# A change to a kernel

A Trainium2 kernel in Tile. Each change is traced through the code before it is run; then its result is given, and at the end why.

## The inputs

From the reference program:

~~~python
D_MODEL = 1024
BATCH = 1
SEQ = 512
DEPTH = 1
DEC_BATCH = 8
DEC_SEQ = 4
PAST_LEN = 4096
PAGE_SIZE = 128
N_ATT_HEADS = 4
QK_DIM = 64
V_DIM = 2 * QK_DIM
ATT_WIDTH = N_ATT_HEADS * V_DIM
GMLP_WIDTH = D_MODEL - ATT_WIDTH
N_GMLP_GROUPS = 4
GMLP_GROUP_CH = GMLP_WIDTH // N_GMLP_GROUPS
GMLP_CHUNK = 128
MIX_WIDTH = ATT_WIDTH + GMLP_WIDTH
Q_COLS = N_ATT_HEADS * 2 * QK_DIM
IN_COLS = 2 * Q_COLS + ATT_WIDTH + 2 * GMLP_WIDTH
D_FF = 4 * D_MODEL
Q_BLOCK = 128
EPS = 1e-6
kernel_name = "hymba_diffattn_chunkgmlp_decode_step"
_first_inputs = setup_inputs
_narrow_inputs = setup_inputs
~~~

The reference program's inputs, by name, type and shape:

~~~text
x_prompt: float32 [1, 512, 1024]
x_sample: float32 [8, 4, 1024]
cache_k: float32 [1, 320, 128, 4, 2, 64]
cache_v: float32 [1, 320, 128, 4, 128]
page_table: int32 [8, 32]
norm_mix: float32 [1, 1024]
w_in: float32 [1, 1024, 2560]
q_gain: float32 [1, 64]
k_gain: float32 [1, 64]
lambda_q1: float32 [1, 64]
lambda_k1: float32 [1, 64]
lambda_q2: float32 [1, 64]
lambda_k2: float32 [1, 64]
subln_gain: float32 [1, 128]
gv_gain: float32 [1, 4, 128]
w_spatial: float32 [1, 4, 128, 128]
b_spatial: float32 [1, 4, 128]
w_out: float32 [1, 1024, 1024]
norm_ffn: float32 [1, 1024]
w_up: float32 [1, 1024, 4096]
w_down: float32 [1, 4096, 1024]
~~~

## The kernel

This version passes the check below. Parts that the changes do not touch are left out, as marked.

~~~python
from contextlib import ExitStack
import concourse.bass as bass
import concourse.tile as tile
from concourse import mybir
from concourse._compat import with_exitstack
from concourse.masks import make_identity
F32 = mybir.dt.float32
F32R = mybir.dt.float32r
I32 = mybir.dt.int32
ACTF = mybir.ActivationFunctionType
ALU = mybir.AluOpType
AX = mybir.AxisListType
# ... lines 13 to 15 left out
T = TP + TS
H = 4
NB = 8
NCH = 64
EPS = 1e-6
SCALE = 0.125
LAM_INIT = 0.2
NEG = -1.0e30
G1 = 4
# ... lines 25 to 30 stand in the diff
    tc: tile.TileContext,
    x_prompt, x_sample, cache_k, cache_v, page_table, norm_mix, w_in,
    q_gain, k_gain, lambda_q1, lambda_k1, lambda_q2, lambda_k2,
    subln_gain, gv_gain, w_spatial, b_spatial, w_out, norm_ffn, w_up, w_down,
    y_prompt, y_sample, k_prompt, v_prompt, k_sample, v_sample, gv_sample,
):
    nc = tc.nc
    V, A, PE, G, SP = nc.vector, nc.scalar, nc.tensor, nc.gpsimd, nc.sync
    xp = x_prompt.rearrange("b (n p) d -> p (b n) d", p=128)
    xs_d = x_sample.rearrange("b t d -> (b t) d")
# ... lines 41 to 48 left out
    kp = k_prompt.rearrange("a b (n p) h c d -> p (a b n) (h c d)", p=128)
    vp = v_prompt.rearrange("a b (n p) h d -> p (a b n) (h d)", p=128)
    kso = k_sample.rearrange("a b t h c d -> (a b t) (h c d)")
    vso = v_sample.rearrange("a b t h d -> (a b t) (h d)")
    gso = gv_sample.rearrange("a b t w -> (a b t) w")
    const = ctx.enter_context(tc.tile_pool(name="const", bufs=1))
# ... lines 55 to 74 stand in the diff
        return ap.unsqueeze(1).to_broadcast([n, k, ap.shape[-1]])
    Thi = big.tile([128, 8, T], F32R, name="Thi")
    Tlo = big.tile([128, 8, T], F32R, name="Tlo")
    R = [big.tile([128, 4 * T], F32, tag=f"r{i}", name=f"r{i}") for i in range(4)]
    qT = R[0][:, 0:2048].rearrange("p (h t) -> p h t", h=4)
    gv = R[1][:, 0:2048].rearrange("p (n c) -> p n c", n=4)
    kT = R[1][:, 0:2048].rearrange("p (h t) -> p h t", h=4)
    vN = R[2][:, 0:2048].rearrange("p (n c) -> p n c", n=4)
    mix = R[3][:, 0:2048].rearrange("p (n c) -> p n c", n=4)
    hN = []
    acc = [R[2 + m // 4][:, (m % 4) * T:(m % 4) * T + T] for m in range(8)]
    ahi = []
    alo = []
    idt = const.tile([128, 128], F32, name="idt")
# ... lines 89 to 92 left out
    strip = const.tile([128, 2, 60], F32, name="strip")
    selb = [const.tile([128, 64], F32, name=f"selb{i}") for i in range(2)]
    mpb = const.tile([128, 4], F32, name="mpb")
    mh = const.tile([128, 4], F32, name="mh")
    maskn = const.tile([64, 32], F32, name="maskn")
    bdm = const.tile([32, 32], F32, name="bdm")
    pf = const.tile([128, 8], F32, name="pf")
    idxK = const.tile([128, NCH], I32, name="idxK")
    idxV = const.tile([128, NCH, 4], I32, name="idxV")
    gcol = const.tile([128, 32], F32, name="gcol")
    bhalf = const.tile([128, 4], F32, name="bhalf")
    wT = const.tile([128, 4, 128], F32, name="wT")
    wTs = const.tile([32, 4, 32], F32, name="wTs")
    bsr = const.tile([32, 20], F32, name="bsr")
    qg = const.tile([128, 64], F32, name="qg")
# ... lines 108 to 117 stand in the diff
    kTs = smp.tile([128, 4, 32], F32, name="kTs")
    mixs = smp.tile([32, 512], F32, name="mixs")
    gvs = smp.tile([32, 512], F32, tag="gvs", name="gvs")
    On = smp.tile([64, 512], F32, name="On")
    oacc = smp.tile([64, 512], F32, name="oacc")
    ml = smp.tile([64, 32], F32, name="ml")
    WL = []
    for c0 in (0, 256, 2048, 2304, 1536, 1792, 512, 768, 1024, 1280):
        for hf in range(2):
            WL.append(wi[:, 4 * hf:4 * hf + 4, c0:c0 + 256])
    def add_wo():
        for c0 in range(0, 1024, 256):
            for hf in range(2):
                WL.append(wo[:, 4 * hf:4 * hf + 4, c0:c0 + 256])
# ... lines 132 to 140 left out
    for g in range(G1):
        if g == G1 - 1:
            seq.append(("wos", 0))
            add_wo()
        seq.append(("prompt", g))
        add_group(g)
    ex = list(range(G1))
    for g in range(G1, NG):
        if ex:
            seq.append(("sample", ex[0]))
            add_group(ex.pop(0))
        seq.append(("joint", g))
        add_group(g)
    raws = {}
    cvt = {}
    st = {"raw": 0, "cv": 0, "use": 0}
# ... lines 157 to 163 stand in the diff
    def w_conv():
        i = st["cv"]
        if i < len(WL):
            raw = raws.pop(i)
            hi = wp.tile([128, 4, 256], F32R, tag="wh", name="wh")
            lo = wp.tile([128, 4, 256], F32R, tag="wl", name="wl")
            A.copy(out=hi, in_=raw)
            V.tensor_tensor(out=lo, in0=raw, in1=hi, op=ALU.subtract)
            cvt[i] = (hi, lo)
            st["cv"] += 1
            w_issue()
    def w_get():
# ... lines 176 to 240 stand in the diff
    def packed(hiw, low, kts, ps, first, last):
        for i, (a, b) in enumerate(kts):
# ... lines 243 to 282 stand in the diff
        make_identity(nc, idt)
        G.iota(F[:, 1].rearrange("p (a b) -> p a b", b=32), pattern=[[1, 4], [0, 32]], **kw)
        G.iota(F[:, 2].rearrange("p (a b) -> p a b", b=8), pattern=[[0, 16], [1, 8]], **kw)
        G.iota(F[:, 3].rearrange("p (a b c) -> p a b c", b=4, c=8), pattern=[[0, 4], [1, 4], [0, 8]], **kw)
        G.iota(F[:, 4].rearrange("p (a b c) -> p a b c", b=8, c=4), pattern=[[0, 4], [1, 8], [0, 4]], **kw)
        G.iota(F[:, 5], pattern=[[1, 128]], **kw)
        G.iota(F[:, 6].rearrange("p (a b) -> p a b", b=4), pattern=[[0, 32], [1, 4]], **kw)
        G.memset(strip, 0.0)
        G.memset(ones, 1.0)
        G.memset(causal, 0.0)
        G.affine_select(out=causal, in_=causal, pattern=[[-1, 128]], compare_op=ALU.is_ge, fill=NEG, base=0,
                        channel_multiplier=1)
        ss = rms_scale([xs], 32)
        V.scalar_tensor_tensor(out=xs, in0=xs, scalar=ss[:32, 0:1], in1=gm[0:32], op0=ALU.mult, op1=ALU.mult)
        ps = dt_()
        for k in range(8):
            PE.transpose(ps[:, 32 * k:32 * k + 32], xs[:, 128 * k:128 * k + 128], idt[:32, :32])
        pack(ps[:, 0:256].rearrange("p (k t) -> p k t", k=8), 8)
        for half in range(2):
            ps = dt_()
            n = 4 if half == 0 else 1
            for i in range(n):
                PE.transpose(ps[:, 128 * i:128 * i + 128], F[:, 4 * half + i], idt)
            V.tensor_copy(out=pf[:, 4 * half:4 * half + n], in_=ps.rearrange("p (f m) -> p f m", f=4)[:, 0:n, 0])
        f32_, fq, f8, fpb, fb4 = (pf[:, i:i + 1] for i in range(5))
        for q in range(4):
            V.tensor_scalar(out=idxK[32 * q:32 * q + 32, :], in0=ptb[32 * q:32 * q + 32, :, q], scalar1=32.0,
                            scalar2=pf[32 * q:32 * q + 32, 0:1], op0=ALU.mult, op1=ALU.add)
        vc = st_()
        V.scalar_tensor_tensor(out=vc[:, 0:1], in0=f32_, scalar=4.0, in1=fq, op0=ALU.mult, op1=ALU.add)
# ... lines 313 to 320 stand in the diff
        V.tensor_scalar(out=mh, in0=F[:, 5, 0:4], scalar1=fq, scalar2=None, op0=ALU.is_equal)
        V.tensor_scalar(out=strip[:, :, 28:32], in0=F[:, 2, 0:8].rearrange("p (c t) -> p c t", c=2), scalar1=f8,
                        scalar2=None, op0=ALU.is_equal)
        V.tensor_scalar(out=Em, in0=F[:, 6, 0:32], scalar1=pf[:, 7:8], scalar2=None, op0=ALU.is_equal)
        V.tensor_scalar(out=bdm, in0=F[0:32, 4, 0:32], scalar1=pf[0:32, 4:5], scalar2=None, op0=ALU.is_equal)
        V.tensor_scalar(out=maskn, in0=F[0:64, 4, 0:32], scalar1=pf[0:64, 4:5], scalar2=None, op0=ALU.is_equal)
        V.scalar_tensor_tensor(out=maskn, in0=F[0:64, 5, 0:32], scalar=pf[0:64, 0:1], in1=maskn, op0=ALU.is_le,
                               op1=ALU.mult)
        V.tensor_scalar(out=maskn, in0=maskn, scalar1=-1.0, scalar2=-NEG, op0=ALU.add, op1=ALU.mult)
        return xt, gm, gsrc, lt, wsn
    def setup2(gsrc, lt, wsn):
        ps = dt_()
        PE.transpose(ps[:, 0:32], gsrc[0:32, 0:128], idt[:32, :32])
        V.tensor_copy(out=gcol, in_=ps[:, 0:32])
        V.tensor_scalar(out=bhalf, in0=gcol[:, 16:20], scalar1=0.5, scalar2=None, op0=ALU.mult)
        V.tensor_scalar(out=sg, in0=sg, scalar1=1.0 - LAM_INIT, scalar2=None, op0=ALU.mult)
        V.tensor_tensor(out=lt[:, 0:128], in0=lt[:, 0:128], in1=lt[:, 128:256], op=ALU.mult)
        e = st_()
        V.tensor_reduce(out=e[:, 0:2], in_=lt[:, 0:128].rearrange("p (a d) -> p a d", a=2), axis=AX.X, op=ALU.add)
        A.activation(out=e[:, 0:2], in_=e[:, 0:2], func=ACTF.Exp)
        V.scalar_tensor_tensor(out=neglam, in0=e[:, 1:2], scalar=-LAM_INIT, in1=e[:, 0:1], op0=ALU.add,
                               op1=ALU.subtract)
        V.memset(lamsgn[0:32], 1.0)
        V.tensor_copy(out=lamsgn[32:64], in_=neglam[32:64])
        ps = dt_()
        for g in range(4):
            PE.transpose(ps[:, 128 * g:128 * g + 128], wsn[:, 128 * g:128 * g + 128], idt)
        A.activation(out=wT.rearrange("p g t -> p (g t)"), in_=ps, func=ACTF.Copy, scale=0.5)
        G.affine_select(out=wT, in_=wT, pattern=[[0, 4], [1, 128]], compare_op=ALU.is_ge, fill=0.0, base=0,
                        channel_multiplier=-1)
        er = st_()
        wsr = zt_()
        V.tensor_copy(out=wsr[:, 0:16].rearrange("p (g t) -> p g t", g=4), in_=wT[:, :, 0:4])
        V.tensor_copy(out=wsr[:, 16:20], in_=bhalf)
        ps = dt_()
        mm(ps[0:32, 0:20], Em, wsr[:, 0:20], True, True)
        V.tensor_copy(out=bsr, in_=ps[0:32, 0:20])
        for g in range(4):
            V.tensor_tensor(out=wTs[:, g].rearrange("p (b t) -> p b t", b=8),
                            in0=bc(bsr[:, 4 * g:4 * g + 4], 32, 8),
                            in1=bdm.rearrange("p (b t) -> p b t", b=8), op=ALU.mult)
# ... lines 362 to 367 left out
    Ob = {}
    aux = {}
    def gK(n):
        if n < NCH:
            t = kvp.tile([128, 2048], F32, tag="kraw", name="kraw", bufs=2)
# ... lines 373 to 381 stand in the diff
                vr[n, q] = t
    def k_tr(n):
        m, jj = divmod(n, 2)
        if jj == 0:
# ... lines 386 to 393 stand in the diff
                    out=t[32 * q:32 * q + 32].rearrange("p (h x e) m -> p h x e m", x=2, e=2)[:, :, c, :, 8 * q + 4 * c:8 * q + 4 * c + 4],
                    in_=qT4.rearrange("p (h x e) m -> p h x e m", x=2, e=2)[:, :, c, :, 4 * b:4 * b + 4])
    def scores(m):
        b, pj = divmod(m, 4)
        if pj == 0:
            qz_fill(b)
        if pj % 2 == 0:
            Sb[b, pj // 2] = psx.tile([128, 512], F32, tag="S", name="S", bufs=2)
        S = Sb[b, pj // 2]
        kt = ktp.pop(m)
# ... lines 404 to 410 stand in the diff
            V.tensor_reduce(out=a[:, k:k + 1], in_=Sb[b, k], axis=AX.X, op=ALU.max)
        V.tensor_tensor(out=a[:, 0:1], in0=a[:, 0:1], in1=a[:, 1:2], op=ALU.max)
        V.tensor_scalar(out=a[:, 4:8], in0=mpb, scalar1=a[:, 0:1], scalar2=None, op0=ALU.mult)
        aux[b] = a
    def sm2(b):
        a = aux.pop(b)
        ps = dt_()
        mm(ps[:, 0:4], Rm, a[:, 4:8], True, True)
        mc = smp.tile([128, 4], F32, tag="mc", name="mc", bufs=2)
        V.tensor_reduce(out=mc[:, 0:1], in_=ps[:, 0:4], axis=AX.X, op=ALU.max)
        V.tensor_scalar(out=mc[:, 1:2], in0=mc[:, 0:1], scalar1=-SCALE, scalar2=None, op0=ALU.mult)
        P = kvp.tile([128, 1024], F32, tag="pp", name="P")
        for k in range(2):
            A.activation(out=P[:, 512 * k:512 * k + 512], in_=Sb.pop((b, k)), func=ACTF.Exp, bias=mc[:, 1:2],
                         scale=SCALE, accum_out=mc[:, 2 + k:3 + k])
        V.tensor_tensor(out=mc[:, 2:3], in0=mc[:, 2:3], in1=mc[:, 3:4], op=ALU.add)
        lm = smp.tile([128, 8], F32, tag="lm", name="lm", bufs=2)
        V.tensor_scalar(out=lm[:, 0:4], in0=mh, scalar1=mc[:, 2:3], scalar2=None, op0=ALU.mult)
        V.tensor_scalar(out=lm[:, 4:8], in0=mh, scalar1=mc[:, 0:1], scalar2=0.25, op0=ALU.mult, op1=ALU.mult)
        Pt[b] = P
        aux[b] = lm
    def ptr(b, k):
        if k == 0:
            PTt[b] = kvp.tile([128, 8, 4, 4, 8], F32, tag="ptt", name="PT")
        ps = dt_()
        for i in range(4):
            n = 4 * k + i
            PE.transpose(ps[:, 128 * i:128 * i + 128], Pt[b][:, 128 * n:128 * n + 128], idt)
        pv = ps.rearrange("p (n h q x) -> p n h q x", n=4, h=4, q=4)
        for i in range(4):
            dst = PTt[b][:, 4 * k + i].rearrange("p q h x -> p h q x")
            if i % 2:
                A.copy(out=dst, in_=pv[:, i])
            else:
                V.tensor_copy(out=dst, in_=pv[:, i])
    def av(n):
        b, j = divmod(n, 8)
        if j == 0:
# ... lines 449 to 454 stand in the diff
                        in0=Ob.pop(b).rearrange("p (h d) -> p h d", h=4),
# ... lines 456 to 462 stand in the diff
        ps = dt_()
        mm(ps[0:64, :], sel, om[:, 0:512], True, True)
        ps2 = dt_()
        mm(ps2[0:64, 0:8], sel, lm, True, True)
        if b == 0:
            V.tensor_copy(out=oacc, in_=ps[0:64, :])
            V.tensor_copy(out=ml[:, 0:8], in_=ps2[0:64, 0:8])
        else:
            V.tensor_tensor(out=oacc, in0=oacc, in1=ps[0:64, :], op=ALU.add)
            V.tensor_tensor(out=ml[:, 0:8], in0=ml[:, 0:8], in1=ps2[0:64, 0:8], op=ALU.add)
    micro = []
    for n in range(NCH + LAG + 1):
        a, c = [], []
        if n >= 2 and n % 2 == 0 and n <= NCH:
            a.append((scores, (n // 2 - 1,)))
# ... lines 478 to 489 stand in the diff
                a.append((fin1, (m // 8,)))
                c.append((fin2, (m // 8,)))
        if n >= 8 and n % 8 == 1 and n < NCH + 8:
            a.append((ptr, ((n - 9) // 8, 0)))
            c.append((ptr, ((n - 9) // 8, 1)))
        if n < NCH:
            c.append((k_tr, (n,)))
        if n >= 8 and n % 8 == 0 and n <= NCH:
            c.append((sm2, (n // 8 - 1,)))
        d = 0.5 if (n < LAG or n >= NCH) else 1.0
        micro.append((d / 2, a))
        micro.append((d / 2, c))
    kv = {"i": 0, "t": 0.0, "on": False, "q": False}
    TAU = [5.0]
    def pump(dt):
        if not kv["on"]:
            return
        kv["t"] += dt
        while kv["i"] < len(micro) and kv["t"] >= micro[kv["i"]][0] * TAU[0]:
            w, fs = micro[kv["i"]]
            if not kv["q"] and any(f is scores for f, _ in fs):
                kv["t"] = w * TAU[0]
                break
            kv["t"] -= w * TAU[0]
# ... lines 514 to 534 stand in the diff
        V.tensor_tensor(out=Tlo[:, k0:k0 + 4, 128 * t:128 * t + 128], in0=psv, in1=hi, op=ALU.subtract)
    def optB(ps, t, hiw, low, half):
        tok = slice(128 * t, 128 * t + 128)
        for b in range(4):
            k = 4 * half + b
            mm(ps, Thi[:, k, tok], hiw[:, b, :], half == 0 and b == 0, False)
            mm(ps, Thi[:, k, tok], low[:, b, :], False, False)
            mm(ps, Tlo[:, k, tok], hiw[:, b, :], False, half == 1 and b == 3)
    def tr_pair(zn, n, dst, scale):
        ps = dt_()
        for j in range(2):
            PE.transpose(ps[:, 128 * j:128 * j + n], zn[:n, 128 * j:128 * j + 128], idt[:n, :n])
        psv = ps[:, 0:256].rearrange("p (j t) -> p j t", j=2)[:, :, 0:n]
        if scale is None:
# ... lines 549 to 654 stand in the diff
        ps = dt_()
        psv = ps[0:64, 0:128].rearrange("p (h s) -> p h s", h=4)
        for c in range(2):
            for h in range(4):
                mm(psv[32 * c:32 * c + 32, h, :], qTs[64 * c:64 * c + 64, h, :], kTs[64 * c:64 * c + 64, h, :], True, True)
        pn = tt_()
        pv = pn[0:64, 0:128].rearrange("p (h s) -> p h s", h=4)
        V.tensor_tensor(out=pv, in0=psv, in1=bc(maskn, 64, 4), op=ALU.add)
        V.tensor_reduce(out=ml[:, 8:12], in_=pv, axis=AX.X, op=ALU.max)
        V.tensor_tensor(out=pv, in0=pv, in1=ml[:, 8:12].unsqueeze(2).to_broadcast([64, 4, 32]), op=ALU.subtract)
        A.activation(out=pn[0:64, 0:128], in_=pn[0:64, 0:128], func=ACTF.Exp, scale=SCALE)
        V.tensor_reduce(out=ml[:, 12:16], in_=pv, axis=AX.X, op=ALU.add)
        yield 1.0
        ps = dt_()
# ... lines 669 to 671 left out
        A.copy(out=pT[0:32], in_=ps[0:32, 0:256])
        yield 0.5
        ps = dt_()
        for h in range(4):
            mm(ps[0:64, 128 * h:128 * h + 128], pT[0:32, 64 * h:64 * h + 64], vs[:, 128 * h:128 * h + 128], True, True)
        A.copy(out=On, in_=ps[0:64, :])
        yield 1.0
    def attn_a(i, h):
        nk = 128 * (i + 1)
        tok = slice(128 * i, 128 * i + 128)
        S = [dt_(), dt_()]
# ... lines 683 to 689 left out
        V.tensor_scalar(out=a[:, 0:2], in0=a[:, 0:2], scalar1=-SCALE, scalar2=None, op0=ALU.mult)
        for c in range(2):
            A.activation(out=P[c][:, 0:nk], in_=S[c][:, 0:nk], func=ACTF.Exp, bias=a[:, c:c + 1], scale=SCALE,
                         accum_out=a[:, 2 + c:3 + c])
        V.reciprocal(out=a[:, 2:4], in_=a[:, 2:4])
        V.tensor_tensor(out=a[:, 3:4], in0=a[:, 3:4], in1=neglam, op=ALU.mult)
        V.tensor_scalar(out=P[0][:, 0:nk], in0=P[0][:, 0:nk], scalar1=a[:, 2:3], scalar2=None, op0=ALU.mult)
        V.scalar_tensor_tensor(out=P[0][:, 0:nk], in0=P[1][:, 0:nk], scalar=a[:, 3:4], in1=P[0][:, 0:nk],
                               op0=ALU.mult, op1=ALU.add)
        aux["a", i, h] = P[0]
    def attn_b(i, h):
        a = aux.pop(("a", i, h))
        ps = dt_()
        for s in range(i + 1):
            PE.transpose(ps[:, 128 * s:128 * s + 128], a[:, 128 * s:128 * s + 128], idt)
        at = tt_()
        A.copy(out=at[:, 0:128 * (i + 1)], in_=ps[:, 0:128 * (i + 1)])
        aux["at", i, h] = at
    def subln(o, n, done):
        cat = tt_()
        cv_ = cat[:n, 0:512]
        A.copy(out=cv_, in_=o)
        sq = tt_()
        sv = sq[:n, 0:512]
# ... lines 714 to 720 stand in the diff
                V.scalar_tensor_tensor(out=cv_[:, hs], in0=cv_[:, hs], scalar=ss[:n, h:h + 1], in1=sg[:n],
                                       op0=ALU.mult, op1=ALU.mult)
            done(cat)
        later(go)
    def attn_c(i, h):
        at = aux.pop(("at", i, h))
        if h == 0:
            aux["oa"] = psx.tile([128, 512], F32, tag="oa", name="oa")
        o = aux["oa"]
        for s in range(i + 1):
            mm(o[:, 128 * h:128 * h + 128], at[:, 128 * s:128 * s + 128], vN[:, s, 128 * h:128 * h + 128], s == 0, s == i)
        if h == 3:
            def go(cat):
                for k0, src in ((0, cat[:, 0:512]), (4, mix[:, i, :])):
                    ps = dt_()
                    for k in range(4):
                        PE.transpose(ps[:, 128 * k:128 * k + 128], src[:, 128 * k:128 * k + 128], idt)
                    split(ps.rearrange("p (k t) -> p k t", k=4), k0, i)
# ... lines 739 to 755 left out
        for _ in range(3):
            flush()
    def out_proj():
# ... lines 759 to 761 left out
        for p in range(4):
            A_, B_ = w_get(), w_get()
# ... lines 764 to 776 left out
        ss = rms_scale(hN, 128)
# ... lines 778 to 782 left out
        V.tensor_copy(out=rb[:, 0:512], in_=psr)
# ... lines 784 to 796 left out
        A.copy(out=acc[m][:, tok], in_=ps[:, 0:n])
        tmp = tt_()
        V.scalar_tensor_tensor(out=tmp[:, 0:n], in0=ps[:, 0:n], scalar=gcol[:, 8 + m:9 + m], in1=rb[:, 0:n],
                               op0=ALU.mult, op1=ALU.mult)
        A.copy(out=Thi[:, m, tok], in_=tmp[:, 0:n])
        V.tensor_tensor(out=Tlo[:, m, tok], in0=tmp[:, 0:n], in1=Thi[:, m, tok], op=ALU.subtract)
# ... lines 803 to 850 left out
    def finish(dp):
# ... lines 852 to 861 left out
        ps = dt_()
# ... lines 863 to 865 left out
        cols = slice(256 * dp, 256 * dp + 256)
        V.tensor_tensor(out=z[0:32], in0=ps[0:32, 0:256], in1=aux["ysum"][:, cols], op=ALU.add)
        SP.dma_start(out=ys[:, cols], in_=z[0:32])
    def ffn_sample(g, first):
# ... lines 870 to 874 left out
        for pr in range(2):
# ... lines 876 to 880 left out
            zs = combine(ps)
            V.tensor_scalar(out=zs[0:32], in0=zs[0:32], scalar1=0.0, scalar2=None, op0=ALU.max)
            V.tensor_tensor(out=zs[0:32], in0=zs[0:32], in1=zs[0:32], op=ALU.mult)
            def go(pr=pr, zs=zs):
                ps = dt_()
                for j in range(2):
                    PE.transpose(ps[:, 32 * j:32 * j + 32], zs[0:32, 128 * j:128 * j + 128], idt[:32, :32])
                psv = ps[:, 0:64].rearrange("p (j t) -> p j t", j=2)
                A.copy(out=apk[:, 2 * pr:2 * pr + 2, 0:32], in_=psv)
                V.tensor_tensor(out=apk[:, 2 * pr:2 * pr + 2, 32:64], in0=psv, in1=apk[:, 2 * pr:2 * pr + 2, 0:32],
                                op=ALU.subtract)
            yield 1.7
            go()
        for dp in range(4):
# ... lines 895 to 900 left out
            cols = slice(256 * dp, 256 * dp + 256)
# ... lines 902 to 909 left out
    def sample_merge():
# ... lines 911 to 913 left out
        V.tensor_tensor(out=mx, in0=ml[:, 4:8], in1=ml[:, 8:12], op=ALU.max)
        V.tensor_tensor(out=w[:, 4:8], in0=ml[:, 4:8], in1=mx, op=ALU.subtract)
        V.tensor_tensor(out=w[:, 8:12], in0=ml[:, 8:12], in1=mx, op=ALU.subtract)
        A.activation(out=w[:, 4:12], in_=w[:, 4:12], func=ACTF.Exp, scale=SCALE)
        V.tensor_tensor(out=w[:, 12:16], in0=w[:, 4:8], in1=ml[:, 0:4], op=ALU.mult)
        V.tensor_tensor(out=w[:, 16:20], in0=w[:, 8:12], in1=ml[:, 12:16], op=ALU.mult)
        V.tensor_tensor(out=w[:, 12:16], in0=w[:, 12:16], in1=w[:, 16:20], op=ALU.add)
        V.reciprocal(out=w[:, 12:16], in_=w[:, 12:16])
        V.tensor_scalar(out=w[:, 12:16], in0=w[:, 12:16], scalar1=lamsgn, scalar2=None, op0=ALU.mult)
        for k in range(2):
            V.tensor_tensor(out=w[:, 4 + 4 * k:8 + 4 * k], in0=w[:, 4 + 4 * k:8 + 4 * k], in1=w[:, 12:16], op=ALU.mult)
        for k, src in enumerate((oacc, On)):
            sv = src.rearrange("p (h d) -> p h d", h=4)
            V.tensor_tensor(out=sv, in0=sv, in1=w[:, 4 + 4 * k:8 + 4 * k].unsqueeze(2).to_broadcast([64, 4, 128]),
                            op=ALU.mult)
        V.tensor_tensor(out=oacc, in0=oacc, in1=On, op=ALU.add)
        t = tt_()
        A.copy(out=t[0:32, 0:512], in_=oacc[32:64])
        V.tensor_tensor(out=t[0:32, 0:512], in0=oacc[0:32], in1=t[0:32, 0:512], op=ALU.add)
        subln(t[0:32, 0:512], 32, cat_sample)
    def cat_sample(cat):
        ps = dt_()
        for k in range(8):
            src = cat[0:32, 128 * k:128 * k + 128] if k < 4 else mixs[:, 128 * k - 512:128 * k - 384]
            PE.transpose(ps[:, 32 * k:32 * k + 32], src, idt[:32, :32])
        pack(ps[:, 0:256].rearrange("p (k t) -> p k t", k=8), 8)
    def out_sample():
        xs = smp.tile([32, 1024], F32, tag="xs", name="hs")
        SP.dma_start(out=xs, in_=xs_d)
        for p in range(4):
            A_, B_ = w_get(), w_get()
# ... lines 945 to 949 left out
            zs = combine(ps)
            cols = slice(256 * p, 256 * p + 256)
            V.tensor_tensor(out=xs[:, cols], in0=xs[:, cols], in1=zs[0:32], op=ALU.add)
            yield 1.7
        ss = rms_scale([xs], 32)
        def go():
            dg = zt_()
            V.tensor_scalar(out=dg[0:32, 0:32], in0=idt[0:32, 0:32], scalar1=ss[0:32, 0:1], scalar2=None, op0=ALU.mult)
            ps = dt_()
            mm(ps[:, 0:32], ones[0:32, :], dg[0:32, 0:32], True, True)
            rb = zt_()
            V.tensor_copy(out=rb[:, 0:32], in_=ps[:, 0:32])
            ps = dt_()
            for m in range(8):
                PE.transpose(ps[:, 32 * m:32 * m + 32], xs[:, 128 * m:128 * m + 128], idt[:32, :32])
            for m in range(8):
                h_split(ps[:, 32 * m:32 * m + 32], m, rb, slice(512, 544), 32)
            V.tensor_copy(out=spk[:, :, 0:32], in_=Thi[:, :, 512:544])
            V.tensor_copy(out=spk[:, :, 32:64], in_=Tlo[:, :, 512:544])
        later(go)
    def drive(gen):
        for cost in gen:
            pump(cost)
# ... lines 973 to 982 stand in the diff
        nf = [0]
        for kind, g in seq:
            if kind == "prompt":
                gen = ffn(g, False, False)
                for i, cost in enumerate(gen):
                    pump(cost)
                    if i == 2:
                        flush()
            elif kind == "wos":
                while kv["i"] < len(micro):
                    pump(1.0)
                sample_merge()
                flush()
# ... lines 996 to 1007 left out
def kernel(**inputs):
# ... lines 1009 to 1015 left out
    for name in _INS:
        a = _np.ascontiguousarray(inputs[name])
        arrays[f"in_{name}_dram"] = a
        args.append(nc.dram_tensor(f"in_{name}_dram", a.shape, _mybir.dt.from_np(a.dtype), kind="ExternalInput").ap())
    for i, (shape, dtype) in enumerate(_OUTS):
        dt = _mybir.dt.from_np(_np.dtype(dtype))
        args.append(nc.dram_tensor(f"out_{i}_dram", shape, dt, kind="ExternalOutput").ap())
# ... lines 1023 to 1026 left out
~~~

## The check

Each version is built for the chip and then run in the instruction-level simulator with its race detector on. The run must end, and the outputs must be finite and agree with the reference within bounds. A version can fail by a data race, a semaphore race, a deadlock, NaN or inf, wrong values, a read of memory that it has not written, or a refusal by the build. The simulator fills memory that was never written with NaN and refuses most reads of bytes that still belong to an earlier tile. Tile gives a tile its slot at its first write; tiles of one tag take their slots in the order in which the code first writes them, while other ready work may be reordered; a deadlock over slots is found when the kernel is built.

## Change 1, to the kernel above

~~~diff
--- before.py
+++ after.py
@@ -25,6 +25,8 @@
 NG = 8
 LAG = 10
 VB = 8
+RAWB = 2
+NQZ = 1
 @with_exitstack
 def kernel_body(
     ctx: ExitStack,
@@ -55,20 +57,28 @@
     big = ctx.enter_context(tc.tile_pool(name="big", bufs=1))
     smp = ctx.enter_context(tc.tile_pool(name="smp", bufs=1))
     tp = ctx.enter_context(tc.tile_pool(name="tp", bufs=5))
-    zp = ctx.enter_context(tc.tile_pool(name="zp", bufs=10))
+    zp = ctx.enter_context(tc.tile_pool(name="zp", bufs=4))
     sm = ctx.enter_context(tc.tile_pool(name="sm", bufs=12))
     wp = ctx.enter_context(tc.tile_pool(name="wp", bufs=3))
     kvp = ctx.enter_context(tc.tile_pool(name="kvp", bufs=1))
     psd = ctx.enter_context(tc.tile_pool(name="psd", bufs=4, space=bass.MemoryType.PSUM))
     psx = ctx.enter_context(tc.tile_pool(name="psx", bufs=1, space=bass.MemoryType.PSUM))
-    def dt_(n=512):
-        return psd.tile([128, 512], F32, tag="d", name="d")
+    ring = {"i": 0, "tags": ("d",)}
+    def dt_():
+        tags = ring["tags"]
+        tag = tags[ring["i"] % len(tags)]
+        ring["i"] += 1
+        if tag == "d":
+            return psd.tile([128, 512], F32, tag="d", name="d")
+        return psx.tile([128, 512], F32, tag=tag, name=tag, bufs=2 if tag == "S" else 1)
     def tt_():
         return tp.tile([128, T], F32, tag="t", name="t")
     def zt_():
         return zp.tile([128, 256], F32, tag="z", name="z")
+    def zn_():
+        return zp.tile([128, 256], F32, tag="zn", name="zn", bufs=8)
     def st_():
-        return sm.tile([128, 8], F32, tag="s", name="s")
+        return sm.tile([128, 24], F32, tag="s", name="s")
     def mm(out, lhsT, rhs, start, stop):
         PE.matmul(out, lhsT=lhsT, rhs=rhs, start=start, stop=stop)
     def bc(ap, n, k):
@@ -108,10 +118,10 @@
     kg = const.tile([128, 64], F32, name="kg")
     sg = const.tile([128, 128], F32, name="sg")
     gg = R[3][:, 0:512]
-    nhalf = const.tile([128, 8], F32, name="nhalf")
+    ssb = [const.tile([128, 24], F32, name=f"ssb{i}") for i in range(2)]
     neglam = const.tile([128, 1], F32, name="neglam")
     lamsgn = const.tile([64, 1], F32, name="lamsgn")
-    qz = [const.tile([128, 16, 32], F32, name=f"qz{i}") for i in range(2)]
+    qz = [const.tile([128, 16, 32], F32, name=f"qz{i}") for i in range(NQZ)]
     spk = smp.tile([128, 8, 64], F32R, name="spk")
     qT4 = smp.tile([32, 16, 32], F32, name="qT4")
     qTs = smp.tile([128, 4, 32], F32, name="qTs")
@@ -157,7 +167,7 @@
     def w_issue():
         i = st["raw"]
         if i < len(WL):
-            t = wp.tile([128, 4, 256], F32, tag="raw", name="raw", bufs=2)
+            t = wp.tile([128, 4, 256], F32, tag="raw", name="raw", bufs=RAWB)
             SP.dma_start(out=t, in_=WL[i])
             raws[i] = t
             st["raw"] += 1
@@ -176,65 +186,71 @@
         i = st["use"]
         st["use"] += 1
         return cvt.pop(i)
-    pend = []
-    def later(fn):
-        pend.append(fn)
+    pend = [[] for _ in range(8)]
+    def later(fn, d=1):
+        pend[d - 1].append(fn)
     def flush():
-        todo, pend[:] = pend[:], []
+        todo = pend.pop(0)
+        pend.append([])
         for fn in todo:
             fn()
-    def rstd_from(ss, n, k, eps=EPS):
-        V.tensor_scalar(out=ss[:n, 0:k], in0=ss[:n, 0:k], scalar1=eps, scalar2=None, op0=ALU.add)
-        G.tensor_tensor(out=ss[:n, 0:k], in0=ss[:n, 0:k], in1=nhalf[:n, 0:k], op=ALU.pow)
+    def rsqrt(x, eps):
+        n, k = x.shape
+        a, b = st_(), st_()
+        y, t = a[:n, 0:k], b[:n, 0:k]
+        yi = y.bitcast(I32)
+        V.tensor_scalar(out=x, in0=x, scalar1=eps, scalar2=None, op0=ALU.add)
+        V.tensor_scalar(out=yi, in0=x.bitcast(I32), scalar1=1, scalar2=None, op0=ALU.logical_shift_right)
+        V.tensor_scalar(out=yi, in0=yi, scalar1=-1.0, scalar2=float(0x5F3759DF), op0=ALU.mult, op1=ALU.add)
+        for i in range(3):
+            V.tensor_tensor(out=t, in0=y, in1=y, op=ALU.mult)
+            V.scalar_tensor_tensor(out=t, in0=t, scalar=-0.5, in1=x, op0=ALU.mult, op1=ALU.mult)
+            V.scalar_tensor_tensor(out=x if i == 2 else y, in0=t, scalar=1.5, in1=y, op0=ALU.add, op1=ALU.mult)
+    def rms_stat(src, n, ss, col):
+        t = tt_()
+        for k in range(2):
+            A.activation(out=t[:n, 0:512], in_=src[:, 512 * k:512 * k + 512], func=ACTF.Square, scale=1.0 / 32.0,
+                         accum_out=ss[:n, col + k:col + k + 1])
     def rms_scale(srcs, n):
         ss = st_()
+        m = len(srcs)
         for i, src in enumerate(srcs):
-            for k in range(2):
-                j = tt_()
-                A.activation(out=j[:n, 0:512], in_=src[:, 512 * k:512 * k + 512], func=ACTF.Square, scale=1.0 / 32.0,
-                             accum_out=ss[:n, 4 * k + i:4 * k + i + 1])
-        m = len(srcs)
-        V.tensor_tensor(out=ss[:n, 0:m], in0=ss[:n, 0:m], in1=ss[:n, 4:4 + m], op=ALU.add)
-        rstd_from(ss, n, m)
+            rms_stat(src, n, ss, 4 + 2 * i)
+        sv = ss[:n, 4:4 + 2 * m].rearrange("p (m k) -> p m k", k=2)
+        V.tensor_tensor(out=ss[:n, 0:m], in0=sv[:, :, 0], in1=sv[:, :, 1], op=ALU.add)
+        rsqrt(ss[:n, 0:m], EPS)
         return ss
-    def head_norm(ps, n, gain, done):
-        zn = zt_()
+    def head_stat(ps, n, ss):
+        zn = zn_()
         A.copy(out=zn[:n], in_=ps)
         sq = zt_()
         A.activation(out=sq[:n], in_=ps, func=ACTF.Square, scale=SCALE)
-        ss = st_()
-        V.tensor_reduce(out=ss[:n, 0:4], in_=sq[:n].rearrange("p (g d) -> p g d", g=4), axis=AX.X, op=ALU.add)
-        rstd_from(ss, n, 4)
-        def go():
-            zv = zn[:n].rearrange("p (g d) -> p g d", g=4)
-            V.tensor_tensor(out=zv, in0=zv, in1=ss[:n, 0:4].unsqueeze(2).to_broadcast([n, 4, 64]), op=ALU.mult)
-            if gain is not None:
-                V.tensor_tensor(out=zv, in0=zv, in1=bc(gain[:n], n, 4), op=ALU.mult)
-            done(zn)
-        later(go)
+        V.tensor_reduce(out=ss, in_=sq[:n].rearrange("p (g d) -> p g d", g=4), axis=AX.X, op=ALU.add)
+        return zn
+    def head_norm(zn, n, ss, gain):
+        zv = zn[:n].rearrange("p (g d) -> p g d", g=4)
+        V.tensor_tensor(out=zv, in0=zv, in1=ss.unsqueeze(2).to_broadcast([n, 4, 64]), op=ALU.mult)
+        if gain is not None:
+            V.tensor_tensor(out=zv, in0=zv, in1=bc(gain[:n], n, 4), op=ALU.mult)
     def gelu2(ps, n):
         c = zt_()
         A.activation(out=c[:n], in_=ps, func=ACTF.Square)
         V.scalar_tensor_tensor(out=c[:n], in0=c[:n], scalar=1.0 / 0.044715, in1=ps, op0=ALU.add, op1=ALU.mult)
         A.activation(out=c[:n], in_=c[:n], func=ACTF.Tanh, scale=0.7978845608028654 * 0.044715)
-        g2 = zt_()
+        g2 = zn_()
         V.scalar_tensor_tensor(out=g2[:n], in0=c[:n], scalar=1.0, in1=ps, op0=ALU.add, op1=ALU.mult)
         return g2
-    def gv_norm(ps, n, g0, dst, done=None):
+    def gv_stat(ps, n, ss):
         g2 = gelu2(ps, n)
         sq = zt_()
         A.activation(out=sq[:n], in_=g2[:n], func=ACTF.Square, scale=128.0 ** -0.5)
-        ss = st_()
-        V.tensor_reduce(out=ss[:n, 0:2], in_=sq[:n].rearrange("p (g d) -> p g d", g=2), axis=AX.X, op=ALU.add)
-        rstd_from(ss, n, 2, 4.0 * EPS)
-        def go():
-            for j in range(2):
-                V.scalar_tensor_tensor(out=dst[:, (g0 + j) * 128:(g0 + j) * 128 + 128],
-                                       in0=g2[:n, j * 128:j * 128 + 128], scalar=ss[:n, j:j + 1],
-                                       in1=gg[:n, (g0 + j) * 128:(g0 + j) * 128 + 128], op0=ALU.mult, op1=ALU.mult)
-            if done is not None:
-                done()
-        later(go)
+        V.tensor_reduce(out=ss, in_=sq[:n].rearrange("p (g d) -> p g d", g=2), axis=AX.X, op=ALU.add)
+        return g2
+    def gv_norm(g2, n, ss, g0, dst):
+        for j in range(2):
+            cs = slice((g0 + j) * 128, (g0 + j) * 128 + 128)
+            V.scalar_tensor_tensor(out=dst[:, cs], in0=g2[:n, j * 128:j * 128 + 128], scalar=ss[:, j:j + 1],
+                                   in1=gg[:n, cs], op0=ALU.mult, op1=ALU.mult)
     def pack(psv, n):
         A.copy(out=spk[:, 0:n, 0:32], in_=psv)
         V.tensor_tensor(out=spk[:, 0:n, 32:64], in0=psv, in1=spk[:, 0:n, 0:32], op=ALU.subtract)
@@ -243,40 +259,43 @@
             for w, rhs in enumerate((hiw, low)):
                 mm(ps, spk[:, a, :], rhs[:, b, :], first and i == 0 and w == 0, last and i == len(kts) - 1 and w == 1)
     def combine(ps):
-        zs = zt_()
+        zs = zn_()
         A.copy(out=zs[0:32], in_=ps[32:64, 0:256])
         V.tensor_tensor(out=zs[0:32], in0=ps[0:32, 0:256], in1=zs[0:32], op=ALU.add)
         return zs
     def setup():
         ptb = R[2].bitcast(I32)[:, 0:256].rearrange("p (n q) -> p n q", q=4)
+        xs = smp.tile([32, 1024], F32, tag="xs", name="xs")
+        gm = kvp.tile([128, 1024], F32, tag="pp", name="gm")
+        xt = kvp.tile([128, 4, 1024], F32, tag="kt", name="xt")
+        gsrc = R[3][:, 512:640]
+        lt = R[3][:, 640:896]
+        wsn = R[3][:, 896:1408]
+        SP.dma_start(out=xs, in_=xs_d)
+        SP.dma_start(out=gm, in_=norm_mix.to_broadcast([128, 1024]))
+        w_issue()
         SP.dma_start(out=ptb, in_=page_table.rearrange("b l -> (b l)").unsqueeze(0).to_broadcast([128, 256]).rearrange("p (n q) -> p n q", q=4))
-        xs = smp.tile([32, 1024], F32, tag="xs", name="xs")
-        SP.dma_start(out=xs, in_=xs_d)
-        for _ in range(2):
-            w_issue()
-        gm = kvp.tile([128, 1024], F32, tag="pp", name="gm")
-        SP.dma_start(out=gm, in_=norm_mix.to_broadcast([128, 1024]))
-        SP.dma_start(out=qg, in_=q_gain.to_broadcast([128, 64]))
-        xt = kvp.tile([128, 4, 1024], F32, tag="kt", name="xt")
+        w_issue()
         for t in range(4):
             SP.dma_start(out=xt[:, t, :], in_=xp[:, t, :])
-        gsrc = R[3][:, 512:640]
-        G.memset(gsrc[0:32, 0:128], 0.0)
-        SP.dma_start(out=gsrc[0:8, 0:128], in_=norm_mix.rearrange("a (k p) -> (a k) p", p=128))
-        SP.dma_start(out=gsrc[8:16, 0:128], in_=norm_ffn.rearrange("a (k p) -> (a k) p", p=128))
-        SP.dma_start(out=gsrc[16:20, 0:128], in_=b_spatial.rearrange("a g t -> (a g) t"))
+            if t == 1 and RAWB > 2:
+                w_issue()
+        SP.dma_start(out=qg, in_=q_gain.to_broadcast([128, 64]))
+        G.memset(gsrc[0:32, :], 0.0)
+        SP.dma_start(out=gsrc[0:8, :], in_=norm_mix.rearrange("a (k p) -> (a k) p", p=128))
+        SP.dma_start(out=gsrc[8:16, :], in_=norm_ffn.rearrange("a (k p) -> (a k) p", p=128))
+        SP.dma_start(out=gsrc[16:20, :], in_=b_spatial.rearrange("a g t -> (a g) t"))
         SP.dma_start(out=gsrc[20:21, 0:64], in_=q_gain)
         SP.dma_start(out=gsrc[20:21, 64:128], in_=q_gain)
+        SP.dma_start(out=wsn.rearrange("p (g s) -> p g s", g=4), in_=w_spatial.rearrange("a g t s -> t (a g) s"))
         SP.dma_start(out=kg, in_=k_gain.to_broadcast([128, 64]))
         SP.dma_start(out=gg, in_=gv_gain.rearrange("a g c -> a (g c)").to_broadcast([128, 512]))
         SP.dma_start(out=sg, in_=subln_gain.to_broadcast([128, 128]))
-        lt = R[3][:, 640:896]
         for i, lv in enumerate((lambda_q1, lambda_q2, lambda_k1, lambda_k2)):
             SP.dma_start(out=lt[:, 64 * i:64 * i + 64], in_=lv.to_broadcast([128, 64]))
-        wsn = R[3][:, 896:1408]
-        SP.dma_start(out=wsn[:, 0:512].rearrange("p (g s) -> p g s", g=4), in_=w_spatial.rearrange("a g t s -> t (a g) s"))
         F = R[2][:, 256:1152].rearrange("p (f m) -> p f m", f=7)
-        G.memset(nhalf, -0.5)
+        for t in ssb:
+            G.memset(t, 1.0)
         kw = dict(base=0, channel_multiplier=0, allow_small_or_imprecise_dtypes=True)
         G.iota(pf[:, 7:8], pattern=[[0, 1]], base=0, channel_multiplier=1, allow_small_or_imprecise_dtypes=True)
         G.iota(F[:, 0].rearrange("p (a b) -> p a b", b=32), pattern=[[0, 4], [1, 32]], **kw)
@@ -313,8 +332,8 @@
         V.tensor_scalar(out=idxV, in0=ptb, scalar1=128.0, scalar2=vc[:, 0:1], op0=ALU.mult, op1=ALU.add)
         gK(0)
         gK(1)
-        for _ in range(2):
-            w_conv()
+        gV(0)
+        gV(1)
         V.tensor_scalar(out=Rm, in0=F[:, 2], scalar1=f8, scalar2=None, op0=ALU.is_equal)
         V.scalar_tensor_tensor(out=Rm, in0=F[:, 1], scalar=fq, in1=Rm, op0=ALU.is_equal, op1=ALU.mult)
         V.tensor_scalar(out=mpb, in0=F[:, 5, 0:4], scalar1=fpb, scalar2=None, op0=ALU.is_equal)
@@ -373,9 +392,9 @@
             G.indirect_dma_start(out=t, out_offset=None, in_=ck,
                                  in_offset=bass.IndirectOffsetOnAxis(ap=idxK[:, n:n + 1], axis=0))
             kr[n] = t
-    def gV(n, qs=range(4)):
+    def gV(n):
         if n < NCH:
-            for q in qs:
+            for q in range(4):
                 t = kvp.tile([128, 512], F32, tag="v", name="v", bufs=VB)
                 G.indirect_dma_start(out=t, out_offset=None, in_=cv,
                                      in_offset=bass.IndirectOffsetOnAxis(ap=idxV[:, n, q:q + 1], axis=0))
@@ -386,8 +405,9 @@
             ktp[m] = kvp.tile([128, 2, 16, 4, 32], F32, tag="kt", name="kt")
         V.transpose(out=ktp[m][:, jj].rearrange("p f i s -> p i f s"),
                     in_=kr.pop(n).rearrange("p (i f d) -> p i f d", i=4, f=16))
+        gK(n + 2)
     def qz_fill(b):
-        t = qz[b % 2]
+        t = qz[b % NQZ]
         for q in range(4):
             for c in range(2):
                 V.tensor_copy(
@@ -404,7 +424,7 @@
         for s in range(4):
             for h in range(4):
                 mm(S[32 * h:32 * h + 32, 256 * (pj % 2):256 * (pj % 2) + 256].rearrange("p (j x) -> p j x", j=2),
-                   qz[b % 2][:, 4 * h + s, :], kt[:, :, 4 * h + s].rearrange("p j i s -> p j (i s)"), s == 0, s == 3)
+                   qz[b % NQZ][:, 4 * h + s, :], kt[:, :, 4 * h + s].rearrange("p j i s -> p j (i s)"), s == 0, s == 3)
     def sm1(b):
         a = st_()
         for k in range(2):
@@ -449,6 +469,7 @@
             Ob[b] = psx.tile([128, 512], F32, tag="O", name="O")
         for q in range(4):
             mm(Ob[b][32 * q:32 * q + 32, :], PTt[b][:, j, q].rearrange("p h x -> p (h x)"), vr.pop((n, q)), j == 0, j == 7)
+        gV(n + 2)
     def fin1(b):
         om = tt_()
         V.tensor_tensor(out=om[:, 0:512].rearrange("p (h d) -> p h d", h=4),
@@ -456,7 +477,7 @@
                         in1=mpb.unsqueeze(2).to_broadcast([128, 4, 128]), op=ALU.mult)
         aux["om", b] = om
         sel = selb[b % 2]
-        G.tensor_copy(out=sel.rearrange("p (c m) -> p c m", c=2), in_=strip[:, :, 28 - 4 * b:60 - 4 * b])
+        V.tensor_copy(out=sel.rearrange("p (c m) -> p c m", c=2), in_=strip[:, :, 28 - 4 * b:60 - 4 * b])
     def fin2(b):
         om, lm = aux.pop(("om", b)), aux.pop(b)
         sel = selb[b % 2]
@@ -478,12 +499,6 @@
             if n % 8 == 0:
                 a.append((sm1, (n // 8 - 1,)))
         m = n - LAG
-        if 1 <= n < NCH:
-            a.append((gK, (n + 1,)))
-        if 0 < m + 2 < NCH + 1 and m >= 0:
-            c.append((gV, (m + 2, (0, 1))))
-        if m >= 1:
-            a.append((gV, (m + 1, (2, 3))))
         if 0 <= m < NCH:
             a.append((av, (m,)))
             if m % 8 == 7:
@@ -514,21 +529,16 @@
             kv["i"] += 1
             for f, args in fs:
                 f(*args)
-    def x_prompt_norm(xt, gm):
-        ss = rms_scale([xt[:, t, :] for t in range(4)], 128)
-        for t in qz:
-            G.memset(t, 0.0)
-        gV(0)
-        gV(1)
-        for t in range(4):
-            V.scalar_tensor_tensor(out=xt[:, t, :], in0=xt[:, t, :], scalar=ss[:, t:t + 1], in1=gm, op0=ALU.mult,
-                                   op1=ALU.mult)
-            for hf in range(2):
-                ps = dt_()
-                for k in range(4):
-                    kk = 4 * hf + k
-                    PE.transpose(ps[:, 128 * k:128 * k + 128], xt[:, t, 128 * kk:128 * kk + 128], idt)
-                split(ps.rearrange("p (k t) -> p k t", k=4), 4 * hf, t)
+    def x_tile(xt, gm, t):
+        ss = rms_scale([xt[:, t, :]], 128)
+        V.scalar_tensor_tensor(out=xt[:, t, :], in0=xt[:, t, :], scalar=ss[:, 0:1], in1=gm, op0=ALU.mult,
+                               op1=ALU.mult)
+        for hf in range(2):
+            ps = dt_()
+            for k in range(4):
+                kk = 4 * hf + k
+                PE.transpose(ps[:, 128 * k:128 * k + 128], xt[:, t, 128 * kk:128 * kk + 128], idt)
+            split(ps.rearrange("p (k t) -> p k t", k=4), 4 * hf, t)
     def split(psv, k0, t):
         hi = Thi[:, k0:k0 + 4, 128 * t:128 * t + 128]
         A.copy(out=hi, in_=psv)
@@ -549,106 +559,116 @@
             A.copy(out=dst, in_=psv)
         else:
             A.activation(out=dst, in_=psv, func=ACTF.Copy, scale=scale)
-    def post_sample(kind, p, ps):
-        zs = combine(ps)
-        src = zs[0:32]
+    def finish_piece(kind, p, ss, items):
         cols = slice(256 * p, 256 * p + 256)
-        if kind == "q":
-            def done(zn):
-                V.transpose(out=qT4[:, 8 * p:8 * p + 8, :], in_=zn[0:32].rearrange("p (f d) -> p f d", f=8))
+        w = 4 if kind in "qk" else 2
+        n = max(i[1] for i in items)
+        def stat():
+            rsqrt(ss[:n, 0:w * len(items)], EPS if kind in "qk" else 4.0 * EPS)
+        def norm(i):
+            z, n, t = items[i]
+            sc = ss[:n, w * i:w * i + w]
+            if kind == "g":
+                if t < 4:
+                    gv_norm(z, n, sc, 2 * p, gv[:, t, :])
+                else:
+                    gv_norm(z, n, sc, 2 * p, gvs)
+                    SP.dma_start(out=gso[:, cols], in_=gvs[:, cols])
+                return
+            gain = kg if kind == "k" else (qg if t == 4 else None)
+            head_norm(z, n, sc, gain)
+            if kind == "k":
+                SP.dma_start(out=kp[:, t, cols] if t < 4 else kso[:, cols], in_=z[:n])
+            if kind == "q" and t == 4:
+                V.transpose(out=qT4[:, 8 * p:8 * p + 8, :], in_=z[0:32].rearrange("p (f d) -> p f d", f=8))
                 kv["q"] = p == 1
-                later(lambda: tr_pair(zn, 32, qTs[:, 2 * p:2 * p + 2, :], None))
-            head_norm(src, 32, qg, done)
-        elif kind == "k":
-            def done(zn):
-                SP.dma_start(out=kso[:, cols], in_=zn[0:32])
-                later(lambda: tr_pair(zn, 32, kTs[:, 2 * p:2 * p + 2, :], None))
-            head_norm(src, 32, kg, done)
+        def tr(i):
+            z, n, t = items[i]
+            if kind == "g":
+                return
+            dst = (qT if kind == "q" else kT)[:, 2 * p:2 * p + 2, 128 * t:128 * t + 128] if t < 4 else \
+                (qTs if kind == "q" else kTs)[:, 2 * p:2 * p + 2, :]
+            tr_pair(z, n, dst, gcol[:, 20:21] if kind == "q" and t < 4 else None)
+        later(stat)
+        for i in range(len(items)):
+            later(lambda i=i: norm(i), 1 + i // 2)
+            later(lambda i=i: tr(i), 2 + i // 2)
+    def post_u(g2, n, p, wts, src, bias, dst):
+        ps = dt_()
+        for j in range(2):
+            g = 2 * p + j
+            mm(ps[:n, 128 * j:128 * j + 128], wts[:, g, :], src[:, 128 * g:128 * g + 128], True, True)
+        for j in range(2):
+            g = 2 * p + j
+            V.scalar_tensor_tensor(out=dst[:, 128 * g:128 * g + 128], in0=ps[:n, 128 * j:128 * j + 128],
+                                   scalar=bias[:, g:g + 1], in1=g2[:n, 128 * j:128 * j + 128],
+                                   op0=ALU.add, op1=ALU.mult)
+    def post(kind, p, t, src, n, ss, items):
+        cols = slice(256 * p, 256 * p + 256)
+        if kind in "qk":
+            i = len(items)
+            items.append((head_stat(src, n, ss[:n, 4 * i:4 * i + 4]), n, t))
         elif kind == "g":
-            gv_norm(src, 32, 2 * p, gvs, lambda: SP.dma_start(out=gso[:, cols], in_=gvs[:, cols]))
+            i = len(items)
+            items.append((gv_stat(src, n, ss[:n, 2 * i:2 * i + 2]), n, t))
         elif kind == "u":
-            g2 = gelu2(src, 32)
-            def go():
-                ps = dt_()
-                for j in range(2):
-                    g = 2 * p + j
-                    mm(ps[0:32, 128 * j:128 * j + 128], wTs[:, g, :], gvs[:, 128 * g:128 * g + 128], True, True)
-                for j in range(2):
-                    g = 2 * p + j
-                    V.scalar_tensor_tensor(out=mixs[:, 128 * g:128 * g + 128], in0=ps[0:32, 128 * j:128 * j + 128],
-                                           scalar=bsr[:, 16 + g:17 + g], in1=g2[0:32, 128 * j:128 * j + 128],
-                                           op0=ALU.add, op1=ALU.mult)
-            later(go)
+            g2 = gelu2(src, n)
+            if t < 4:
+                later(lambda: post_u(g2, 128, p, wT, gv[:, t, :], bhalf, mix[:, t, :]))
+            else:
+                later(lambda: post_u(g2, 32, p, wTs, gvs, bsr[:, 16:20], mixs))
+        elif t < 4:
+            A.copy(out=vN[:, t, cols], in_=src)
+            if p == 1:
+                SP.dma_start(out=vp[:, t, :], in_=vN[:, t, :])
         else:
             vs = aux["vs"]
             V.tensor_copy(out=vs[:, cols], in_=src)
             SP.dma_start(out=vso[:, cols], in_=vs[:, cols])
-    def post_prompt(kind, p, t, ps):
-        cols = slice(256 * p, 256 * p + 256)
-        tok = slice(128 * t, 128 * t + 128)
-        if kind == "q":
-            head_norm(ps, 128, None,
-                      lambda zn: later(lambda: tr_pair(zn, 128, qT[:, 2 * p:2 * p + 2, tok], gcol[:, 20:21])))
-        elif kind == "k":
-            def done(zn):
-                SP.dma_start(out=kp[:, t, cols], in_=zn)
-                later(lambda: tr_pair(zn, 128, kT[:, 2 * p:2 * p + 2, tok], None))
-            head_norm(ps, 128, kg, done)
-        elif kind == "g":
-            gv_norm(ps, 128, 2 * p, gv[:, t, :])
-        elif kind == "u":
-            g2 = gelu2(ps, 128)
-            def go():
-                ps = dt_()
-                for j in range(2):
-                    g = 2 * p + j
-                    mm(ps[:, 128 * j:128 * j + 128], wT[:, g, :], gv[:, t, 128 * g:128 * g + 128], True, True)
-                for j in range(2):
-                    g = 2 * p + j
-                    V.scalar_tensor_tensor(out=mix[:, t, 128 * g:128 * g + 128], in0=ps[:, 128 * j:128 * j + 128],
-                                           scalar=bhalf[:, g:g + 1], in1=g2[:, 128 * j:128 * j + 128],
-                                           op0=ALU.add, op1=ALU.mult)
-            later(go)
-        else:
-            A.copy(out=vN[:, t, cols], in_=ps)
-            if p == 1:
-                SP.dma_start(out=vp[:, t, :], in_=vN[:, t, :])
-    def in_proj(first):
+    def in_proj(xt, gm, between):
         for pi in range(10):
             kind, p = "qgukv"[pi // 2], pi % 2
             if pi == 8:
                 aux["vs"] = smp.tile([32, 512], F32, tag="gvs", name="vs")
             A_, B_ = w_get(), w_get()
-            sps = None
+            ss = ssb[pi % 2]
+            items = []
+            sps = dt_()[0:64, 0:256]
+            packed(*A_, [(b, b) for b in range(4)], sps, True, False)
+            packed(*B_, [(4 + b, b) for b in range(4)], sps, False, True)
+            flush()
+            zs = combine(sps)[0:32]
             if kind == "q":
-                sps = dt_()[0:64, 0:256]
-                packed(*A_, [(b, b) for b in range(4)], sps, True, False)
-                packed(*B_, [(4 + b, b) for b in range(4)], sps, False, True)
-                post_sample(kind, p, sps)
-                if p == 0:
-                    first()
-                    kv["on"] = True
-                flush()
-                yield 1.7
+                s1 = []
+                sst = st_()
+                post(kind, p, 4, zs, 32, sst, s1)
+                finish_piece(kind, p, sst, s1)
+            else:
+                post(kind, p, 4, zs, 32, ss, items)
+            if pi == 0:
+                x_tile(xt, gm, 0)
+                w_conv()
+            yield 1.7
             for t in range(4):
                 ps = dt_()[:, 0:256]
                 optB(ps, t, *A_, 0)
                 if t == 3:
-                    if kind != "q":
-                        sps = dt_()[0:64, 0:256]
-                        packed(*A_, [(b, b) for b in range(4)], sps, True, False)
                     w_conv()
                 optB(ps, t, *B_, 1)
-                if t == 3 and kind != "q":
-                    packed(*B_, [(4 + b, b) for b in range(4)], sps, False, True)
                 if t == 3:
                     w_conv()
                 flush()
-                post_prompt(kind, p, t, ps)
-                if t == 3 and kind != "q":
-                    post_sample(kind, p, sps)
-                yield 2.6 + (1.7 if t == 3 and kind != "q" else 0.0)
-        for _ in range(3):
+                post(kind, p, t, ps, 128, ss, items)
+                if pi == 0:
+                    if t < 3:
+                        x_tile(xt, gm, t + 1)
+                    if t == 0:
+                        between()
+                        kv["on"] = True
+                if t == 3 and items:
+                    finish_piece(kind, p, ss, items)
+                yield 2.6
+        for _ in range(5):
             flush()
     def new_tokens():
         vs = aux.pop("vs")
@@ -714,7 +734,7 @@
         A.activation(out=sv, in_=o, func=ACTF.Square, scale=128.0 ** -0.5)
         ss = st_()
         V.tensor_reduce(out=ss[:n, 0:4], in_=sv.rearrange("p (h d) -> p h d", h=4), axis=AX.X, op=ALU.add)
-        rstd_from(ss, n, 4)
+        rsqrt(ss[:n, 0:4], EPS)
         def go():
             for h in range(4):
                 hs = slice(128 * h, 128 * h + 128)
@@ -973,10 +993,8 @@
     with tc.manual_schedule():
         xt, gm, gsrc, lt, wsn = setup()
         w_conv()
-        def first():
-            x_prompt_norm(xt, gm)
-            setup2(gsrc, lt, wsn)
-        drive(in_proj(first))
+        w_conv()
+        drive(in_proj(xt, gm, lambda: setup2(gsrc, lt, wsn)))
         drive(new_tokens())
         drive(attention())
         drive(out_proj())
~~~

### Trace

1. The hunks, in the diff's order.
 - Constants `RAWB = 2` and `NQZ = 1` are added.
 - Pools: tag "z" goes from 10 to 4 slots, a new tag "zn" gets 8, "s" tiles grow from 8 to 24 columns, and `dt_` reads a `ring` whose only tag is "d".
 - Const tiles: `nhalf` goes, two `ssb` tiles come, and `qz` shrinks from two tiles to one.
 - `later`/`flush` get eight delay levels.
 - `rstd_from` (GpSimd pow) becomes `rsqrt` (integer seed plus Newton steps on VectorE).
 - Norm helpers are split into stat and apply parts.
 - `setup` reorders loads, memsets `ssb`, and issues `gV(0)` and `gV(1)`.
 - `gK` moves into `k_tr` and `gV` into `av`; the `sel` copy moves to VectorE.
 - `x_prompt_norm` is replaced by a per-tile `x_tile`.
 - `in_proj` is rewritten around `finish_piece` and `post`.

2. Space. "z" plus "zn" is 12 tiles of 1024 B against 10, which is +2048 B. "s" is 12 × 64 B = +768 B. `ssb` less `nhalf` is 192 − 32 = +160 B. `qz` is −2048 B. Net is +928 B per partition. The whole total cannot be formed, since `cond`-style left-out const tiles are not printed. The PSUM tags stay "d", "S", "oa", "O".

3. `rsqrt`. `yi = y.bitcast(I32)` takes a logical shift of `x`, then `-1.0*yi + 0x5F3759DF`. The Trainium skill says the Vector engine computes integers in fp32 past 2^24 inexactly, so the seed is off by some tens of units in the last place. Three Newton steps absorb that. The third writes `x`, reading `t` and `y`; `x` is no longer needed. Values are positive after `eps`. Correct.

4. Are rows 32..127 of a sample column in `ss` unwritten? `finish_piece` uses `n = max(...)` = 128 over all five items, while the sample stat fills 32 rows. `for t in ssb: G.memset(t, 1.0)` writes all 24 columns first. Width is at most 4 × 5 = 20 columns. For "q" the sample has its own `sst` with n = 32 and columns 0..3. Closed by that memset.

5. Delay order. `later(stat)` goes to `pend[0]`, ahead of norm 0 and 1 in the same list; norm 2 and 3 and transposes 0 and 1 go one flush later; norm 4 and transposes 2 and 3 at the third; transpose 4 at the fourth. The next piece flushes before `combine` and once per t, five times in all, so everything is done within it. The five final flushes cover the last piece.

6. "zn" slots. Per "k" piece the order is `combine` (a0), the sample `zn` (a1), then four prompt tiles (a2..a5). In the next piece b2 needs one slot back, and a0 was last read in its own piece. b3 is first written after the third flush (t = 1) and needs a second one, and item 0's transpose (a1) ran in the second. b4 needs a third one, and a2 (item 1) was also transposed in the second flush. The next piece's c0 needs a slot too, and a4 is long finished. No cycle on this tag.

7. "u" after "g". `post_u` for groups 2 and 3 at pi = 5 reads `gv` written by flushes during pi = 4. For pi = 4 it reads groups 0 and 1, whose norms ran during pi = 3. In order.

8. Gathers. `gV(0)` and `gV(1)` follow the `idxV` write and take 8 slots, which is `VB`. `gV(n + 2)` comes after the four `vr.pop` matmuls of `av(n)`, so slots come free. `gK(n + 2)` follows the transpose that frees one of two "kraw" slots. The last trips stop at `if n < NCH`.

9. Tag "kt". `xt` and the `ktp` tiles share one slot in `kvp`. `kv["on"] = True` is now set at t = 0 of the first piece, and the following `yield 2.6` pumps two micro entries, each costing 0.25 × 5 = 1.25, so `k_tr(0)` is written before `x_tile(2)` and `x_tile(3)`, which still read `xt`. Can this hang? `V.transpose` needs the slot that `xt` holds until `x_tile(3)`. If VectorE is held to program order under `tc.manual_schedule()`, the later `x_tile` work sits behind it and the cycle closes at build. If ready work may pass, `x_tile` does not depend on `kt` and proceeds. The meaning of that context is not shown; this stays possible, not certain.

10. `x_prompt_norm` held more than the norm: `for t in qz: G.memset(t, 0.0)`. Who writes `qz` now? `x_tile` does not; `setup` memsets `gsrc`, `ssb`, `strip`, `ones` and `causal`; `setup2` shows only `lamsgn`. The diff adds no memset of `qz`. The one remaining writer is `qz_fill`.

11. What does `qz_fill` cover? For each q and c it writes partitions 32q..32q+31, feature index with x = c, and columns `8 * q + 4 * c` to +4. For b = 0, q = 0, c = 0 that is columns 0..3 of f = 4h + 0 and 4h + 1; for c = 1, columns 4..7 of f = 4h + 2 and 4h + 3. So each 32-column row has 4 written and 28 never written. The columns do not depend on b, so later fills (b = 4, b = 7) rewrite the same four.

12. Who reads the rest? `scores(0)` issues a matmul with `qz[b % NQZ][:, 4 * h + s, :]` as stationary operand: all 128 partitions and all 32 columns. `qz` is a const tile with its own bytes, so nothing else put zeros there. The block-diagonal layout needs those zeros: each output column sums over all partitions. Unwritten bytes hold NaN in the simulator, and the first score's matmul already reads them.

13. Having one `qz` is otherwise only a serialisation: `qz_fill(b + 1)` waits for the matmuls of b.

14. Weighing. The missing zeros in `qz` are met on every schedule, at the first `scores`; the "kt" cycle depends on whether VectorE work may pass the blocked transpose and would come earlier, at build. The certain fault leads: a read of never-written memory is expected, showing as NaN if it is not refused at the read.

Verdict before the run: it reads memory that it has not written, or goes out of bounds (chance of passing: 3 in 100).

### Result

The version deadlocked.

~~~text
DeadlockException: Deadlock detected!
Tile raw_625 (needed by I-626, InstDMACopy from kernel.py::171) is waiting for a slot of tag 'raw' (without tag= or offset=, a tile's tag is its name) of pool 'wp' (bufs=2); all of that tag's slots are held by raw_286, raw_352.
Tile kraw_467 (needed by I-470, InstDMACopy from kernel.py::392) is waiting for a slot of tag 'kraw' (without tag= or offset=, a tile's tag is its name) of pool 'kvp' (bufs=2); all of that tag's slots are held by kraw_226, kraw_230.
Tile kt_465 (needed by I-466, InstStreamTranspose from kernel.py::406) is waiting for a slot of tag 'kt' (without tag= or offset=, a tile's tag is its name) of pool 'kvp' (bufs=1); all of that tag's slots are held by xt_132.
If the tiles on a line above must be live at the same time, raise bufs= for their tag or give some of them another tag.
  line 1041, in kernel: with _tile.TileContext(nc) as tc:
~~~

## Trying a fix

Step 9 found it: kt_465, needed by transpose I-466, waits on xt_132, while VectorE's later `x_tile` work stands behind it. The raw and kraw lines follow. Pumping must start after `x_tile(3)`. Steps 10 to 12 name the second omission: `qz` needs its zeros.

~~~diff
--- before.py
+++ after.py
@@ -297,4 +297,6 @@
         for t in ssb:
             G.memset(t, 1.0)
+        for t in qz:
+            G.memset(t, 0.0)
         kw = dict(base=0, channel_multiplier=0, allow_small_or_imprecise_dtypes=True)
         G.iota(pf[:, 7:8], pattern=[[0, 1]], base=0, channel_multiplier=1, allow_small_or_imprecise_dtypes=True)
@@ -665,4 +667,5 @@
                     if t == 0:
                         between()
+                    if t == 2:
                         kv["on"] = True
                 if t == 3 and items:
~~~

At t = 2 `x_tile(3)` is written before pumping begins, so every reader of `xt` precedes `k_tr(0)` and the slot comes free. The memset precedes every `qz_fill`, which rewrites the same four columns per row. No tile is added. The micro entries left over drain at "wos". The remaining risk is a holder of tag "z", now four slots, in left-out lines, or another hidden fault; passing is likely. Chance of passing: 83 in 100.

The patched version passed the check.

The run confirms that the patched version passes the check; it was not run on a chip. Moving the switch cures the slot cycle for the check and keeps the per-tile `x_tile`; it gives up pumping during the turns t = 0 and t = 1 of the first piece. The risk named for tag "z" was a guess at left-out lines.

## Why change 1 failed

The rule: the next tile of a one-slot tag waits for the last use of the earlier one, so that use must not stand behind the waiting instruction. The code and the message show it. Before the change `first()` ran all of `x_prompt_norm` ahead of `kv["on"] = True`; that call also zeroed `qz`. By the check, every byte that a matmul operand reads must have been written.

On a chip. The build stops while the instructions are being ordered, so no program exists and nothing reaches a chip.

The trace in hindsight. Step 9 found the cycle, with the right counts, then discounted it: "this stays possible, not certain". It left open that later VectorE work in `x_tile(2)` might pass the blocked transpose. The printed `with tc.manual_schedule():` around the calls, and a pump that places the background work by hand, pointed to written order; with one "kt" slot that order decides the case.

Step 14 then ranked the missing `qz` zeros first, though it said that the cycle would come earlier, at build. When the build stops, the first `scores` never runs.

The `qz` reasoning of steps 10 to 12 stands on the code, but no run had that fault alone: the failing version stopped at build, and the patched version restores the zeros.

In step 2, "`cond`-style" names nothing in the printed code.

To carry over. When a change starts background work earlier under a hand-written schedule, count which entry the first pump reaches and check that no use of the tile holding its one-slot tag stands behind the waiting instruction on its engine or depends on it. Rank a build-time slot cycle above any fault that needs the program to run.
